# A change to a kernel

A Trainium2 kernel in Tile. Each change is traced through the code before it is run; then its result is given, and at the end why.

## The reference

~~~python
import numpy as np
def setup_inputs():
    batch, seq, dim = 32, 2048, 2048
    return {
        "x": np.random.randn(batch, seq, dim).astype(np.float32),
        "residual": np.random.randn(batch, seq, dim).astype(np.float32),
        "gamma": np.ones(dim, dtype=np.float32),
        "eps": np.float32(1e-6),
    }
def reference(x: np.ndarray, residual: np.ndarray, gamma: np.ndarray,
              eps: float) -> np.ndarray:
    z = x + residual
    rms = np.sqrt(np.mean(z ** 2, axis=-1, keepdims=True) + eps)
    return (z / rms * gamma).astype(np.float32)
import numpy as _np_drawn
_drawn = setup_inputs
def setup_inputs():
    _np_drawn.random.seed(128762925)
    return _drawn()
~~~

## The kernel

This version passes the check below.

~~~python
from contextlib import ExitStack
import concourse.bass as bass
import concourse.tile as tile
from concourse import bass_utils, mybir
from concourse._compat import with_exitstack
@with_exitstack
def kernel_body(
    ctx: ExitStack,
    tc: tile.TileContext,
    x: bass.AP,
    residual: bass.AP,
    gamma: bass.AP,
    eps: float,
    out: bass.AP,
):
    nc = tc.nc
    P = nc.NUM_PARTITIONS
    fp32 = mybir.dt.float32
    Act = mybir.ActivationFunctionType
    mult = mybir.AluOpType.mult
    x_f = x.flatten_outer_dims()
    r_f = residual.flatten_outer_dims()
    o_f = out.flatten_outer_dims()
    n_rows, D = x_f.shape
    R = 7
    STEP = 4
    U = 16
    lead = [3, 5]
    n_full = (n_rows // P - sum(lead)) // R
    sizes = lead + [R] * n_full
    starts = [0]
    for k in sizes:
        starts.append(starts[-1] + P * k)
    assert starts[-1] == n_rows
    n_tiles = len(sizes)
    last = n_tiles - 1
    LO = 3
    n_iter = (last - LO) // 2
    HI = LO + 2 * n_iter
    assert n_iter >= 1
    def rows(t, i):
        k = sizes[i]
        return t[starts[i] : starts[i] + P * k, :].rearrange("(p r) m -> p r m", r=k)
    inv_d = 1.0 / float(D)
    def sb(name, shape):
        return ctx.enter_context(nc.sbuf_tensor(name, shape, fp32))
    def ps(name, shape):
        return ctx.enter_context(nc.psum_tensor(name, shape, fp32))
    sems = []
    def sem(name):
        sems.append(ctx.enter_context(nc.semaphore(name)))
        return sems[-1]
    ctx.enter_context(tc.tile_critical())
    z = [sb(f"z{p}", [P, R, D]) for p in range(2)]
    r_area = sb("r_area", [P, R + STEP, D])
    eps_tile = sb("eps_tile", [P, 1])
    ssq = [[sb(f"ssq{p}{h}", [P, 4]) for h in range(2)] for p in range(2)]
    rms = [[sb(f"rms{p}{h}", [P, 4]) for h in range(2)] for p in range(2)]
    rstd = [[sb(f"rstd{p}{h}", [P, 4]) for h in range(2)] for p in range(2)]
    tail_ssq = sb("tail_ssq", [P, R])
    tail_rms = sb("tail_rms", [P, R])
    tail_rstd = sb("tail_rstd", [P, R])
    sq_junk = ps("sq_junk", [P, D])
    gamma_tile = ps("gamma_tile", [P, D])
    names = ["x_in", "r_in", "s_out", "add_a", "add_b", "rms_a", "rms_b", "done"]
    ev = {k: [sem(f"{k}{p}") for p in range(2)] for k in names}
    x_tail = [sem(f"x_tail{k}") for k in range(4)]
    g_in = sem("g_in")
    dve = sem("dve_own")
    act = sem("act_own")
    s_tail = sem("s_tail")
    fin = sem("fin")
    tail_ev = {k: sem(f"tail_{k}") for k in ("add", "rms", "done")}
    tail = [(0, 2), (2, 4), (4, 6), (6, 7)]
    def entry(i):
        if i == 0:
            return R + STEP - sizes[0]
        return 0 if i % 2 else STEP
    def parts(i):
        if i == 0:
            return [(0, 2), (2, sizes[0])]
        k = sizes[i] if i < 2 else R
        return [(STEP, k), (0, STEP)] if i % 2 else [(0, R - STEP), (R - STEP, R)]
    class Turn:
        def __init__(self, i, it=None):
            self.i, self.it, self.p = i, it, i % 2
        def at(self, d):
            n = ((self.i + d) // 2 + 1) * U
            return n if self.it is None else self.it * (U // 2) + n
        def wait(self, eng, kind, d=0):
            eng.wait_ge(ev[kind][(self.i + d) % 2], self.at(d))
    def inc(ins, kind, i):
        return ins.then_inc(ev[kind][i % 2], U)
    def load_x(sp, t, d=0):
        i = t.i + d
        inc(sp.dma_start(out=z[i % 2][:, : sizes[i], :], in_=rows(x_f, i)), "x_in", i)
    def load_r(sp, t, d=0):
        i = t.i + d
        e = entry(i)
        inc(
            sp.dma_start(out=r_area[:, e : e + sizes[i], :], in_=rows(r_f, i)),
            "r_in",
            i,
        )
    def sp_turn(sp, t):
        i = t.i
        t.wait(sp, "done", -1)
        inc(
            sp.dma_start(out=rows(o_f, i - 1), in_=z[(i - 1) % 2][:, : sizes[i - 1], :]),
            "s_out",
            i - 1,
        )
        if i == last:
            return
        t.wait(sp, "add_a")
        load_r(sp, t, 1)
        t.wait(sp, "s_out", -1)
        if i + 1 == last:
            for k, (a, b) in enumerate(tail):
                sp.dma_start(
                    out=z[last % 2][:, a:b, :], in_=rows(x_f, last)[:, a:b, :]
                ).then_inc(x_tail[k], U)
        else:
            load_x(sp, t, 1)
    def add(v, i, a, b):
        e = entry(i)
        s = z[i % 2][:, a:b, :]
        return v.tensor_add(out=s, in0=s, in1=r_area[:, e + a : e + b, :])
    def scale(v, i, a, b, rs, c=0):
        for g in range(a, b):
            s = z[i % 2][:, g, :]
            ins = v.scalar_tensor_tensor(
                out=s,
                in0=s,
                scalar=rs[:, c + g - a : c + g - a + 1],
                in1=gamma_tile[:, :],
                op0=mult,
                op1=mult,
            )
        return ins
    def dve_turn(v, t, own):
        i, p = t.i, t.p
        t.wait(v, "x_in")
        t.wait(v, "r_in")
        (a0, b0), (a1, b1) = parts(i)
        inc(add(v, i, a0, b0), "add_a", i)
        inc(add(v, i, a1, b1), "add_b", i)
        for h, (a, b) in enumerate(parts(i)):
            n = b - a
            t.wait(v, "rms_a" if h == 0 else "rms_b")
            v.reciprocal(out=rstd[p][h][:, :n], in_=rms[p][h][:, :n]).then_inc(dve, U)
            v.wait_ge(dve, own(i, h))
            ins = scale(v, i, a, b, rstd[p][h])
        inc(ins, "done", i)
    class Chain:
        def __init__(self, eng, s):
            self.eng, self.s, self.n, self.base = eng, s, 0, None
        def wait(self):
            if self.n:
                self.eng.wait_ge(self.s, self.n if self.base is None else self.base + self.n)
        def next(self, ins):
            ins.then_inc(self.s, 1)
            self.n += 1
    def act_part(s, chain, src, a, b, sq, rm):
        for g in range(a, b):
            if g > a:
                chain.wait()
            chain.next(
                s.activation(
                    out=sq_junk[:, :],
                    in_=src[:, g, :],
                    func=Act.Square,
                    accum_out=sq[:, g - a : g - a + 1],
                )
            )
        chain.wait()
        return s.activation(
            out=rm, in_=sq[:, : b - a], func=Act.Sqrt, bias=eps_tile[:, :], scale=inv_d
        )
    def act_turn(s, t, chain):
        i, p = t.i, t.p
        for h, (a, b) in enumerate(parts(i)):
            chain.wait()
            t.wait(s, "add_a" if h == 0 else "add_b")
            inc(
                act_part(s, chain, z[p], a, b, ssq[p][h], rms[p][h][:, : b - a]),
                "rms_a" if h == 0 else "rms_b",
                i,
            )
    stage = r_area[:, 5:7, :].rearrange("p r m -> p (r m)")
    stage = stage.rearrange("p (a b) -> p a b", a=16)[:, :, : D // 16]
    def sync_program(sp):
        load_x(sp, Turn(0))
        load_r(sp, Turn(0))
        sp.wait_ge(tail_ev["add"], 1)
        for q in range(4):
            sp.dma_start(
                out=stage[32 * q : 32 * q + 1],
                in_=gamma.partition_broadcast(1).rearrange("p (a b) -> p a b", a=16),
            ).then_inc(g_in, U)
        load_r(sp, Turn(1))
        load_x(sp, Turn(1))
        for i in range(1, n_tiles):
            sp_turn(sp, Turn(i))
        for k, (a, b) in enumerate(tail):
            sp.wait_ge(tail_ev["done"], k + 1)
            sp.dma_start(
                out=rows(o_f, last)[:, a:b, :], in_=z[last % 2][:, a:b, :]
            ).then_inc(s_tail, U)
    def vector_program(v):
        v.memset(eps_tile[:, :], float(eps))
        v.memset(stage, 0.0).then_inc(tail_ev["add"], 1)
        v.wait_ge(g_in, 4 * U)
        v.stream_shuffle(gamma_tile[:, :].rearrange("p (a b) -> p a b", a=16), stage, [0] * 32)
        for i in range(LO):
            dve_turn(v, Turn(i), lambda i, h: (2 * i + h + 1) * U)
        with v.Fori(0, 2 * n_iter, 2) as it:
            for i in range(LO, LO + 2):
                dve_turn(v, Turn(i, it), lambda i, h: it * (2 * U) + (2 * i + h + 1) * U)
        for i in range(HI, last):
            dve_turn(v, Turn(i), lambda i, h: (2 * i + h + 1) * U)
        base = 2 * last * U
        t = Turn(last)
        t.wait(v, "r_in")
        def tail_scale(k):
            a, b = tail[k]
            v.wait_ge(tail_ev["rms"], k + 1)
            v.reciprocal(out=tail_rstd[:, a:b], in_=tail_rms[:, a:b]).then_inc(dve, U)
            v.wait_ge(dve, base + (k + 1) * U)
            scale(v, last, a, b, tail_rstd, a).then_inc(tail_ev["done"], 1)
        for k, (a, b) in enumerate(tail):
            v.wait_ge(x_tail[k], U)
            add(v, last, a, b).then_inc(tail_ev["add"], 1)
            if k:
                tail_scale(k - 1)
        tail_scale(len(tail) - 1)
    def scalar_program(s):
        chain = Chain(s, act)
        for i in range(LO):
            act_turn(s, Turn(i), chain)
        with s.Fori(0, 2 * n_iter, 2) as it:
            n = chain.n
            chain.base = it * R
            for i in range(LO, LO + 2):
                act_turn(s, Turn(i, it), chain)
            assert chain.n - n == 2 * R
        chain.base = None
        chain.n = n + 2 * R * n_iter
        for i in range(HI, last):
            act_turn(s, Turn(i), chain)
        for k, (a, b) in enumerate(tail):
            chain.wait()
            s.wait_ge(tail_ev["add"], k + 2)
            act_part(
                s, chain, z[last % 2], a, b, tail_ssq[:, a:b], tail_rms[:, a:b]
            ).then_inc(tail_ev["rms"], 1)
    sync_program(nc.sync)
    vector_program(nc.vector)
    scalar_program(nc.scalar)
    nc.gpsimd.wait_ge(ev["s_out"][(last - 1) % 2], ((last - 1) // 2 + 1) * U)
    nc.gpsimd.wait_ge(s_tail, U * len(tail))
    ids = [a.num for a in sems]
    assert ids == list(range(ids[0], ids[0] + len(ids)))
    nc.gpsimd.sem_clear(range(ids[0], ids[-1] + 1))
_INS = ['x', 'residual', 'gamma', 'eps']
_OUTS = [((32, 2048, 2048), 'float32')]
_NUMBERS = {'eps': 9.999999974752427e-07}
def kernel(**inputs):
    import numpy as _np
    import concourse.bacc as _bacc
    import concourse.tile as _tile
    from concourse import mybir as _mybir
    from concourse.bass_utils import run_bass_kernel_spmd as _run
    nc = _bacc.Bacc("TRN2", target_bir_lowering=False, num_devices=1)
    arrays, args = {}, []
    for name in _INS:
        if name in _NUMBERS:
            args.append(_NUMBERS[name])
            continue
        a = _np.ascontiguousarray(inputs[name])
        if a.dtype.kind in "iu":
            a = a.astype(_np.int64)
        arrays[f"in_{name}_dram"] = a
        args.append(nc.dram_tensor(f"in_{name}_dram", a.shape, _mybir.dt.from_np(a.dtype), kind="ExternalInput").ap())
    for i, (shape, dtype) in enumerate(_OUTS):
        dt = _mybir.dt.from_np(_np.dtype(dtype))
        args.append(nc.dram_tensor(f"out_{i}_dram", shape, dt, kind="ExternalOutput").ap())
    with _tile.TileContext(nc) as tc:
        kernel_body(tc, *args)
    r = _run(nc, [arrays], core_ids=[0])
    got = tuple(r.results[0][f"out_{i}_dram"] for i in range(len(_OUTS)))
    return got[0]
~~~

## The check

Each version is built for the chip and then run in the instruction-level simulator with its race detector on. The run must end, and the outputs must be finite and agree with the reference within bounds. A version can fail by a data race, a semaphore race, a deadlock, NaN or inf, wrong values, a read of memory that it has not written, or a refusal by the build. The simulator fills memory that was never written with NaN and refuses most reads of bytes that still belong to an earlier tile. Tile gives a tile its slot at its first write; tiles of one tag take their slots in the order in which the code first writes them, while other ready work may be reordered; a deadlock over slots is found when the kernel is built.

## Change 1, to the kernel above

~~~diff
--- before.py
+++ after.py
@@ -25,13 +25,21 @@
     R = 7
     STEP = 4
     U = 16
-    lead = [3, 5]
-    n_full = (n_rows // P - sum(lead)) // R
+    lead = [3, 4]
+    n_full = (n_rows // P - sum(lead) - 1) // R
     sizes = lead + [R] * n_full
     starts = [0]
-    for k in sizes:
-        starts.append(starts[-1] + P * k)
+    for i, k in enumerate(sizes):
+        starts.append(starts[-1] + P * k + (P if i == 1 else 0))
     assert starts[-1] == n_rows
+    sp_patches = [(0, 16, 0, 3), (0, 4, 1, 3), (0, 3, 2, 3)]
+    pool_patches = [(5, 2, 2, 1), (8, 8, 2, 3), (5, 11, 1, 3)]
+    first_row = {}
+    n = starts[1] + P * sizes[1]
+    for q in sp_patches + pool_patches:
+        first_row[q] = n
+        n += q[1] * q[3]
+    assert n == starts[2]
     n_tiles = len(sizes)
     last = n_tiles - 1
     LO = 3
@@ -41,6 +49,13 @@
     def rows(t, i):
         k = sizes[i]
         return t[starts[i] : starts[i] + P * k, :].rearrange("(p r) m -> p r m", r=k)
+    def patch_rows(t, q):
+        n = first_row[q]
+        return t[n : n + q[1] * q[3], :].rearrange("(p r) m -> p r m", r=q[3])
+    def patch(area, q):
+        e, n, j, r = q
+        p = 8 * e + j
+        return area[p : p + 8 * (n - 1) + 1 : 8, STEP : STEP + r, :]
     inv_d = 1.0 / float(D)
     def sb(name, shape):
         return ctx.enter_context(nc.sbuf_tensor(name, shape, fp32))
@@ -57,6 +72,7 @@
     ssq = [[sb(f"ssq{p}{h}", [P, 4]) for h in range(2)] for p in range(2)]
     rms = [[sb(f"rms{p}{h}", [P, 4]) for h in range(2)] for p in range(2)]
     rstd = [[sb(f"rstd{p}{h}", [P, 4]) for h in range(2)] for p in range(2)]
+    tiny = sb("tiny", [16, 64])
     tail_ssq = sb("tail_ssq", [P, R])
     tail_rms = sb("tail_rms", [P, R])
     tail_rstd = sb("tail_rstd", [P, R])
@@ -69,7 +85,12 @@
     dve = sem("dve_own")
     act = sem("act_own")
     s_tail = sem("s_tail")
-    fin = sem("fin")
+    clean = [sem(f"clean{k}") for k in range(2)]
+    m_in = sem("m_in")
+    m_out = sem("m_out")
+    q_in = sem("q_in")
+    q_out = sem("q_out")
+    t_in = sem("t_in")
     tail_ev = {k: sem(f"tail_{k}") for k in ("add", "rms", "done")}
     tail = [(0, 2), (2, 4), (4, 6), (6, 7)]
     def entry(i):
@@ -79,8 +100,7 @@
     def parts(i):
         if i == 0:
             return [(0, 2), (2, sizes[0])]
-        k = sizes[i] if i < 2 else R
-        return [(STEP, k), (0, STEP)] if i % 2 else [(0, R - STEP), (R - STEP, R)]
+        return [(STEP, R), (0, STEP)] if i % 2 else [(0, R - STEP), (R - STEP, R)]
     class Turn:
         def __init__(self, i, it=None):
             self.i, self.it, self.p = i, it, i % 2
@@ -110,11 +130,17 @@
             "s_out",
             i - 1,
         )
+        if i == 2:
+            for q in sp_patches:
+                sp.dma_start(out=patch_rows(o_f, q), in_=patch(z[1], q)).then_inc(m_out, U)
         if i == last:
             return
         t.wait(sp, "add_a")
         load_r(sp, t, 1)
         t.wait(sp, "s_out", -1)
+        if i == 2:
+            sp.wait_ge(m_out, len(sp_patches) * U)
+            sp.wait_ge(q_out, len(pool_patches) * U)
         if i + 1 == last:
             for k, (a, b) in enumerate(tail):
                 sp.dma_start(
@@ -140,10 +166,17 @@
         return ins
     def dve_turn(v, t, own):
         i, p = t.i, t.p
-        t.wait(v, "x_in")
-        t.wait(v, "r_in")
+        if i == 1:
+            v.wait_ge(m_in, 2 * len(sp_patches) * U)
+            v.wait_ge(q_in, 2 * len(pool_patches) * U)
+        else:
+            t.wait(v, "x_in")
+            t.wait(v, "r_in")
         (a0, b0), (a1, b1) = parts(i)
         inc(add(v, i, a0, b0), "add_a", i)
+        if i == 1:
+            t.wait(v, "x_in")
+            t.wait(v, "r_in")
         inc(add(v, i, a1, b1), "add_b", i)
         for h, (a, b) in enumerate(parts(i)):
             n = b - a
@@ -187,7 +220,7 @@
                 "rms_a" if h == 0 else "rms_b",
                 i,
             )
-    stage = r_area[:, 5:7, :].rearrange("p r m -> p (r m)")
+    stage = z[0][:, 3:5, :].rearrange("p r m -> p (r m)")
     stage = stage.rearrange("p (a b) -> p a b", a=16)[:, :, : D // 16]
     def sync_program(sp):
         load_x(sp, Turn(0))
@@ -198,6 +231,10 @@
                 out=stage[32 * q : 32 * q + 1],
                 in_=gamma.partition_broadcast(1).rearrange("p (a b) -> p a b", a=16),
             ).then_inc(g_in, U)
+        for k, t, area in ((0, r_f, r_area), (1, x_f, z[1])):
+            sp.wait_ge(clean[k], 1)
+            for q in sp_patches:
+                sp.dma_start(out=patch(area, q), in_=patch_rows(t, q)).then_inc(m_in, U)
         load_r(sp, Turn(1))
         load_x(sp, Turn(1))
         for i in range(1, n_tiles):
@@ -210,6 +247,7 @@
     def vector_program(v):
         v.memset(eps_tile[:, :], float(eps))
         v.memset(stage, 0.0).then_inc(tail_ev["add"], 1)
+        v.memset(r_area[:, STEP:R, :], 0.0).then_inc(clean[0], 1)
         v.wait_ge(g_in, 4 * U)
         v.stream_shuffle(gamma_tile[:, :].rearrange("p (a b) -> p a b", a=16), stage, [0] * 32)
         for i in range(LO):
@@ -254,7 +292,34 @@
             act_part(
                 s, chain, z[last % 2], a, b, tail_ssq[:, a:b], tail_rms[:, a:b]
             ).then_inc(tail_ev["rms"], 1)
+    def pool_program(g):
+        g.memset(z[1][:, STEP:R, :], 0.0).then_inc(clean[1], 1)
+        turn = 0
+        g.wait_ge(clean[0], 1)
+        g.wait_ge(clean[1], 1)
+        def patches(move):
+            nonlocal turn
+            at = 0
+            for q in pool_patches:
+                n = (q[0] - at) % 16
+                if n:
+                    c = slice(4 * turn, 4 * turn + (4 if n > 1 else 1))
+                    g.dma_start(out=tiny[:n, c], in_=x_f[:n, c]).then_inc(t_in, U)
+                    turn += 1
+                move(q)
+                at = (q[0] + q[1]) % 16
+            assert at == 0
+        for t, area in ((r_f, r_area), (x_f, z[1])):
+            patches(
+                lambda q: g.dma_start(out=patch(area, q), in_=patch_rows(t, q)).then_inc(q_in, U)
+            )
+        Turn(1).wait(g, "done")
+        patches(
+            lambda q: g.dma_start(out=patch_rows(o_f, q), in_=patch(z[1], q)).then_inc(q_out, U)
+        )
+        g.wait_ge(t_in, turn * U)
     sync_program(nc.sync)
+    pool_program(nc.gpsimd)
     vector_program(nc.vector)
     scalar_program(nc.scalar)
     nc.gpsimd.wait_ge(ev["s_out"][(last - 1) % 2], ((last - 1) // 2 + 1) * U)
~~~

### Trace

1. Hunks in order.
- Sizes: `lead = [3, 4]`, 128 extra rows after tile 1, six patches, `first_row`.
- `patch_rows` and `patch`: a DRAM view and an SBUF view with partition step 8, rows 4 to 4+r.
- `tiny` [16, 64] in SBUF.
- `fin` removed; `clean0/1`, `m_in`, `m_out`, `q_in`, `q_out`, `t_in` added.
- `parts(1)` becomes (4,7), (0,4).
- `sp_turn(2)`: three patch stores, waits on `m_out`, `q_out`.
- `dve_turn(1)`: new waits before add_a; `x_in`/`r_in` waits move before add_b.
- `stage` moves to `z[0][:, 3:5]`.
- SP patch loads behind `clean[k]`.
- DVE memset of `r_area[:, 4:7]`.
- `pool_program`: memset of `z[1][:, 4:7]`, patch loads and stores, `tiny` DMAs.

2. Do the rows add up? 65536/128 = 512; (512−7−1)//7 = 72, so `last` = 73, `n_iter` = 35, `HI` = 73, as before. starts: 0, 384, 384+512+128 = 1024, and 1024+72·896 = 65536. Patch rows are 48+12+9+2+24+33 = 128, from 896 to 1024. Both asserts hold and each output row is stored once.

3. Do patches overlap or overrun? Partitions, p = 8e+j with step 8: (0,16,0) gives 0..120; (0,4,1) gives 1..25; (0,3,2) gives 2..18; (5,2,2) gives 42, 50 (row 4 only); (8,8,2) gives 66..122; (5,11,1) gives 41..121. Residue 1 holds 1..25 and 41..121; residue 2 holds 2..18, 42..50, 66..122. All are disjoint and below 128. The shapes [n, r, 2048] match `patch_rows`.

4. Is the strided view legal? Only DMAs use it. The Trainium skill, "DMA: Bandwidth & Descriptors", states that the partition comes from dim 0 only and that later dims stepping partitions mis-address. Here the step of 8 is in dim 0, and the later dims step 2048 and 1 elements inside the row. Whether the builder restricts a DMA's dim-0 step, the Trainium skill does not say; this remains an open risk, not a finding. No cast, transpose or PSUM operand appears on any new DMA, and the Pool memset targets SBUF.

5. Who writes what add_a of tile 1 reads? `entry(1)` = 0, so `add(v,1,4,7)` reads `r_area[:, 4:7]` and `z[1][:, 4:7]` on all partitions. The two memsets cover both fully. Memset against patch load: SP runs `sp.wait_ge(clean[k], 1)` before each group; Pool runs `g.wait_ge(clean[0], 1)` and `g.wait_ge(clean[1], 1)`, the second covering its own memset across Q7 cores. DVE then waits `m_in` ≥ 96 and `q_in` ≥ 96. SP issues 2×3 loads of 16 = 96, Pool the same, and nothing else increments either. The same page warns that shared DMA semaphores are only safe at the full count; 96 is the full count in both cases. The memsets are ordered before the add through clean → DMA → `m_in`.

6. Do the moved waits leave a hole? add_b reads rows 0:4 of `z[1]` and `r_area`, written by `load_x(1)` and `load_r(1)` with `sizes[1]` = 4. The waits `x_in1` ≥ 16 and `r_in1` ≥ 16 stand directly before it. add_a touches only rows 4:7, disjoint from those loads. Next increments: `r_in1` by `load_r(3)` after add_a(2), `x_in1` by `load_x(3)` after `s_out`(1); both follow DVE's waits.

7. Reuse of `r_area`. Tile 0 uses rows 8:11, disjoint from the memset 4:7. `load_r(2)` writes 4:11 after `t.wait(sp, "add_a")` of tile 1, the last reader of 4:7; tile 0's reads of 8:11 precede it on DVE's FIFO queue, with a `dve` self-wait between. It may fly together with `load_r(1)` on 0:4, which is disjoint. `load_r(3)` writes 0:7 after add_a(2), which reads 4:7 and follows add_b(1).

8. The moved `stage`. Tile 0 occupies `z[0]` rows 0:3, and stage lies in 3:5. Chain: memset → `tail_ev["add"]` 1 → gamma DMAs → `g_in` 64 → `stream_shuffle`, which reads only the memset view. `load_x(2)` overwrites rows 0:7 after `s_out0` ≥ 16, behind `done0`. Between the shuffle and `done0` DVE executes `v.wait_ge(dve, 16)` on a later reciprocal, so the shuffle's read lies well before the overwrite.

9. Zero rows: ssq = 0, Sqrt(0 + 1e-6) = 1e-3, reciprocal 1000, product 0. Finite, and never stored. Part widths 3 and 4 fit the [P, 4] statistics. `chain.n` reaches 3+7+7 = 17 before the loop and is counted, not constant; each loop body still adds 14. `dve` counts are two per tile before the last, unchanged. The `i == 1` branch lies outside the `Fori` (tiles 3, 4).

10. Stores of tile 1. SP's patch stores follow `t.wait(sp, "done", -1)`, `done1` ≥ 16; Pool's follow `Turn(1).wait(g, "done")`, the same value. `done1` rides on the last scale of part (0,4), issued after the scales of rows 4:7. `load_x(3)` overwrites `z[1]` only after `s_out1` ≥ 16, `m_out` ≥ 48 and `q_out` ≥ 48, each the full count. Could Pool's wait be met by tile 3's increment instead? done(3) needs `x_in1` = 32, which needs `q_out` = 48, which needs Pool past that wait. Only tile 1's increment can meet it.

11. `tiny`. Per call: n = 5 (at → 7), n = 1 (at → 0), n = 5 (at → 16 % 16 = 0); the assert holds. Nine turns, columns 0:4, 4:5, 8:12, … 32:36, disjoint and under 64; never read. `t_in` is awaited at 144, the full count.

12. Cycle check. DVE's memsets precede its first wait, Pool's memset precedes its waits. SP needs `clean0/1`; DVE(1) needs `m_in`, `q_in`, neither depending on tile 1; Pool needs `done1`; SP(2) needs `q_out`. The chain runs forward only.

13. Final clear. `fin` had no use. The semaphores number 34 instead of 28, allocated consecutively. Pool clears after `t_in` 144, `s_out0` and `s_tail` 64; SP's waits on `clean`, `m_out`, `q_out` precede those stores, and DVE's on `m_in`, `q_in` precede the tail `done`. SBUF: 200 KiB plus under 1 KiB against about 208 KiB usable, more than 5 KiB spare.

14. No fault follows from the printed lines. The riskiest new access is `load_x(3)` overwriting `z[1][:, 4:7]` while Pool's patch stores read it, closed by `sp.wait_ge(q_out, len(pool_patches) * U)`. What remains is the handling of step-8 partition DMAs, interleaved and in flight together, by the build and the detector. The version is expected to pass.

Verdict before the run: it passes the check (chance of passing: 77 in 100).

### Result

The version failed with a semaphore race.

~~~text
SemaphoreRace: Pool (I-853) drains, which waits for semaphore $128  to reach 96, the software DGE's count for the DMAs it queued on it, but the semaphore is at 0 after being decremented or cleared by Pool (I-850) without a dma_reset: on hardware Pool is still waiting (dma_reset the semaphore before clearing it).
~~~

## Trying a fix

The message says that a Pool drain waits for `$128` to reach 96, the software DGE's own count of DMAs queued on that semaphore, after Pool's I-850 cleared it without a `dma_reset`. Before change 1, no DMA was issued from Pool. `pool_program` queues three patch loads for each of `r_f` and `x_f` on `q_in`: 6 · 16 = 96, so `$128` is `q_in`. I-850 is likely the closing `nc.gpsimd.sem_clear`. Step 13 ordered that clear after the completions, but the queue's record still expects 96. `q_out` (3 · 16 = 48) and `t_in` (9 · 16 = 144) have the same slip. The repair here resets all three records before the clear. Immediately before `sem_clear`, every wait on them has been met; a reset inside `pool_program` could precede SP's wait on `q_out`.

~~~diff
--- before.py
+++ after.py
@@ -327,4 +327,5 @@
     ids = [a.num for a in sems]
     assert ids == list(range(ids[0], ids[0] + len(ids)))
+    nc.gpsimd.dma_reset(range(q_in.num, t_in.num + 1))
     nc.gpsimd.sem_clear(range(ids[0], ids[-1] + 1))
 _INS = ['x', 'residual', 'gamma', 'eps']
~~~

`q_in`, `q_out` and `t_in` are allocated in a row, and the assertion on `ids` confirms consecutive numbers, so the range holds exactly the three semaphores of Pool's DMAs. The reset follows their completions and the waits on them, through `done1`, `q_out` and the final stores. No count or space changes. The main risk is the call: the message names `dma_reset`, but no printed line shows its argument, taken here to be a range as for `sem_clear`. A later fault may also have been hidden. Chance of passing: 79 in 100.

The patched version passed the check.

The run confirms that one `dma_reset` over `q_in`, `q_out` and `t_in` ends the error, and that the call takes a range. The patch cures the fault the message names and keeps the whole change; no overlap is given up. It does not show that `q_out` and `t_in` each needed the reset, since only `q_in` was reported; the patched version was not run on a chip.

## Why change 1 failed

The rule comes from the message: a semaphore on which Pool has queued DMAs carries a count kept by the software DGE, and decrementing or clearing the semaphore leaves that count standing. A later drain on Pool then waits for a count that the semaphore no longer holds. Where such a drain follows, resetting the count before the clear, as the message says, avoids this. The same `sem_clear` was safe in the kernel before the change because every `dma_start` there came from SP, so Pool had no count to wait for.

The message says Pool is still waiting on hardware, which would be a hang; on a chip: not run.

The trace in hindsight. Step 13 reached the line and tested half of it: "Pool clears after `t_in` 144, `s_out0` and `s_tail` 64". It asked only whether earlier waits and increments precede the clear. It did not ask whether a clear written for SP-issued DMAs also suits Pool-issued ones.

The printed code showed the change of kind: `g.dma_start(...)` increments `q_in`, `q_out` and `t_in`, all inside the cleared range, while the earlier Pool program held only waits and the clear. Step 4 looked at the new DMAs for operand legality only. The drain and its rule are not printed with the kernel, so the step could have flagged this as open rather than proved it.

Step 14's "What remains is the handling of step-8 partition DMAs" is false: the clear of the semaphores that Pool's DMAs increment was open too. The step-8 partition views were not the cause, and the patched version passes with them unchanged. The orderings in steps 5, 10, 11 and 13 hold, and together they make a reset just before the clear come after the DMAs it covers: Pool itself waits only for `t_in`, and for `q_in` and `q_out` the order runs through the waits of DVE and SP that step 13 names.

To carry over. When a change adds DMAs issued from GpSimd to a kernel that clears or decrements semaphores, check whether their completion semaphores are among these and whether a `dma_reset` of them comes first. Ordering the clear behind every wait and increment does not settle this.
